# A change to a kernel

A Trainium2 kernel in Tile. Each change is traced through the code before it is run; then its result is given, and at the end why.

## The inputs

From the reference program:

~~~python
D_MODEL = 1024
BATCH = 1
SEQ = 512
DEPTH = 1
RET_HEADS = 4
RET_DK = 128
RET_DV = D_MODEL // RET_HEADS
GDN_HEADS = 4
GDN_DK = 128
GDN_DV = D_MODEL // GDN_HEADS
CHUNK = 64
CONV_K = 4
N_GROUPS = 4
EXPERTS_PER_GROUP = 4
TOP_K = 2
D_FF_EXPERT = 512
ROPE_BASE = 10000.0
NORM_EPS = 1e-6
L2_EPS = 1e-6
N_MOD = 6
RET_QK = RET_HEADS * RET_DK
RET_V = RET_HEADS * RET_DV
GDN_QK = GDN_HEADS * GDN_DK
GDN_V = GDN_HEADS * GDN_DV
IN_WIDTHS = (RET_QK, RET_QK, RET_V, RET_V, GDN_QK, GDN_QK, GDN_V, GDN_V, GDN_HEADS, GDN_HEADS, D_MODEL, D_MODEL)
D_IN = sum(IN_WIDTHS)
F32 = jnp.float32
kernel_name = 'hybrid_retention_gdn_hmoe_block'
_drawn_inputs = setup_inputs
def setup_inputs(seed: int = 0) -> dict:
    key = jax.random.key(seed)
    ks = jax.random.split(key, 20)
    L, G, E, F = DEPTH, N_GROUPS, EXPERTS_PER_GROUP, D_FF_EXPERT
    def nrm(k, shape, scale):
        return jax.random.normal(k, shape, F32) * scale
    dt = jnp.exp(jax.random.uniform(ks[8], (L, GDN_HEADS), F32, math.log(1e-3), math.log(1e-1)))
    return {
        'x': nrm(ks[0], (BATCH, SEQ, D_MODEL), 1.0),
        'c': nrm(ks[1], (BATCH, D_MODEL), 1.0),
        'mod_w': nrm(ks[2], (L, D_MODEL, N_MOD * D_MODEL), 0.5 * D_MODEL ** -0.5),
        'mod_b': nrm(ks[3], (L, N_MOD * D_MODEL), 0.02),
        'norm_mix_w': 1.0 + nrm(ks[4], (L, D_MODEL), 0.02),
        'w_in': nrm(ks[5], (L, D_MODEL, D_IN), D_MODEL ** -0.5),
        'gdn_conv_w': nrm(ks[6], (L, CONV_K, 2 * GDN_QK + GDN_V), CONV_K ** -0.5),
        'gdn_a_log': jnp.log(jax.random.uniform(ks[7], (L, GDN_HEADS), F32, 1.0, 16.0)),
        'gdn_dt_bias': dt + jnp.log(-jnp.expm1(-dt)),
        'gdn_norm_w': 1.0 + nrm(ks[9], (L, GDN_DV), 0.02),
        'w_out': nrm(ks[10], (L, D_MODEL, D_MODEL), D_MODEL ** -0.5),
        'norm_ffn_w': 1.0 + nrm(ks[11], (L, D_MODEL), 0.02),
        'w_group': nrm(ks[12], (L, D_MODEL, G), D_MODEL ** -0.5),
        'b_group': nrm(ks[13], (L, G), 0.01),
        'w_router': nrm(ks[14], (L, D_MODEL, G * E), D_MODEL ** -0.5),
        'b_router': nrm(ks[15], (L, G, E), 0.01),
        'w_gate': nrm(ks[16], (L, G, E, D_MODEL, F), D_MODEL ** -0.5),
        'w_up': nrm(ks[17], (L, G, E, D_MODEL, F), D_MODEL ** -0.5),
        'w_down': nrm(ks[18], (L, G, E, F, D_MODEL), F ** -0.5),
        'norm_out_w': 1.0 + nrm(ks[19], (D_MODEL,), 0.02),
    }
def setup_inputs(seed=0):
    import zlib
    import numpy as np
    out = dict(_drawn_inputs(seed))
    spreads = {}
    factors = {'mod_b': 2.874,
     'norm_mix_w': 6.74,
     'gdn_norm_w': 8.0,
     'norm_ffn_w': 5.133,
     'b_group': 8.0,
     'b_router': 56.727,
     'norm_out_w': 7.823}
    for name, (base, spread) in spreads.items():
        noise = np.random.default_rng([zlib.crc32(name.encode()), seed]).standard_normal(out[name].shape)
        drawn = base * np.exp(spread * noise) if base else spread * noise
        out[name] = jnp.asarray(drawn.astype(out[name].dtype))
    for name, factor in factors.items():
        out[name] = (out[name] * factor).astype(out[name].dtype)
    return out
~~~

## The kernel

This version passes the check below. Parts that the changes do not touch are left out, as marked.

~~~python
import math
from contextlib import ExitStack
import numpy as np
import concourse.bass as bass
import concourse.tile as tile
from concourse import mybir
from concourse._compat import with_exitstack
F32 = mybir.dt.float32
FR = mybir.dt.float32r
I32 = mybir.dt.int32
AF = mybir.ActivationFunctionType
ALU = mybir.AluOpType
AX = mybir.AxisListType
PSUM = bass.MemoryType.PSUM
P = 128
D = 1024
# ... lines 17 to 24 left out
NE = 16
# ... lines 26 to 32 left out
LB = 16
RQ, RK, RV, RG, GQ, GK, GV, GZ, GA, GB, GTA, GTB = 0, 512, 1024, 2048, 3072, 3584, 4096, 5120, 6144, 6148, 6152, 7176
EO = [g * 4 + i for i in range(4) for g in range(4)]
NOV = 7
EC = 5
NY = NE - 2
def _constants():
    j = np.arange(P)[:, None]
    i = np.arange(P)[None, :]
    parts = [
# ... lines 43 to 48 left out
    for b in LEVELS:
        parts.append((j // (2 * b) == i // (2 * b)) & (j // b % 2 == 0) & (i // b % 2 == 1))
    sq = np.concatenate([np.asarray(p, np.float64) for p in parts], axis=1)
# ... lines 52 to 58 left out
    for h in range(H):
        lg = math.log(1.0 - 2.0 ** (-5.0 - h))
        dec.append(np.where(rel >= 0, np.exp(np.maximum(rel, 0.0) * lg), 0.0) * DK ** -0.5)
# ... lines 62 to 64 left out
    rt[:, 4:20] = np.arange(NE) * CAP
# ... lines 66 to 69 left out
class Side:
    def __init__(self):
        self.gens = []
    def add(self, g):
        self.gens.append(g)
    def step(self, n=1):
        for _ in range(n):
            for _ in range(len(self.gens)):
                g = self.gens.pop(0)
# ... lines 79 to 82 left out
                self.gens.append(g)
# ... lines 84 to 87 left out
    def each(self):
        for g in list(self.gens):
# ... lines 90 to 95 left out
def body(ctx, tc, x, c, mod_w, mod_b, norm_mix_w, w_in, gdn_conv_w, gdn_a_log, gdn_dt_bias, gdn_norm_w, w_out,
         norm_ffn_w, w_group, b_group, w_router, b_router, w_gate, w_up, w_down, norm_out_w, c_sq, c_ret, c_rt, out):
    nc = tc.nc
    act, dve, pe, pool, sp = nc.scalar, nc.vector, nc.tensor, nc.gpsimd, nc.sync
# ... lines 100 to 104 left out
    cp = ctx.enter_context(tc.tile_pool(name="cp", bufs=1))
# ... lines 106 to 108 left out
    dram = ctx.enter_context(tc.tile_pool(name="dram", bufs=1, space=bass.MemoryType.DRAM))
    mrows = dram.tile([4, D], F32, name="mrows")
    il = dram.tile([NE * CAP, 1], I32, name="il")
# ... lines 112 to 118 left out
    tmp = ctx.enter_context(tc.tile_pool(name="tmp", bufs=2))
    rl_free, hi_free, lo_free = [], [], []
# ... lines 121 to 123 left out
    def more_raw(*slots):
        for i in slots:
            rl_free.append(slot(i, [P, 2048], F32, f"raw{i}"))
    def more_parts(*slots):
        for i, j in slots:
            hi_free.append(slot(i, [P, 2048], FR, f"hi{i}"))
            lo_free.append(slot(j, [P, 2048], FR, f"lo{j}"))
            slot_of[id(hi_free[-1])] = i
# ... lines 132 to 135 left out
    def rsqrt(o, i, mul, add):
        n = o.shape[1]
        xx = tmp.tile([P, 32], F32, tag="nx", name="nx", bufs=3)[:, :n]
        yy = tmp.tile([P, 32], F32, tag="ny", name="ny", bufs=3)[:, :n]
        aa = tmp.tile([P, 32], F32, tag="na", name="na", bufs=3)[:, :n]
        dve.tensor_scalar(out=xx, in0=i, scalar1=mul, scalar2=add, op0=ALU.mult, op1=ALU.add)
        dve.tensor_scalar(out=aa.bitcast(I32), in0=xx.bitcast(I32), scalar1=1, scalar2=None,
# ... lines 143 to 145 left out
        for it in range(3):
            dve.tensor_tensor(out=aa, in0=yy, in1=yy, op=ALU.mult)
            dve.scalar_tensor_tensor(out=aa, in0=aa, scalar=-0.5, in1=xx, op0=ALU.mult, op1=ALU.mult)
# ... lines 149 to 152 left out
    sp.dma_start(out=crow, in_=c[0].rearrange("(p k) -> p k", k=KB))
    vec = cp.tile([P, P], F32, tag="vec", name="vec")
    xt = None
    sp.dma_start(out=sq2, in_=sqv[:, 0:2])
    sp.dma_start(out=vec[0:48], in_=mod_b[0].rearrange("(r q) -> r q", q=P))
    sp.dma_start(out=vec[48:56], in_=norm_mix_w[0].rearrange("(r q) -> r q", q=P))
    sp.dma_start(out=vec[56:64], in_=norm_ffn_w[0].rearrange("(r q) -> r q", q=P))
    sp.dma_start(out=vec[64:128], in_=gdn_conv_w[0].rearrange("i (r q) -> (i r) q", q=P))
# ... lines 161 to 176 left out
    for t in range(NT):
        sp.dma_start(out=xt[:, t], in_=xv[:, t])
    cols = cp.tile([P, P], F32, tag="cols", name="cols")
    pc = pst("pc")
    pe.transpose(out=pc[:, :P], in_=vec, identity=ident)
    dve.tensor_copy(out=cols, in_=pc[:, :P])
    cs = cp.tile([P, KB], F32, name="cs")
    act.activation(out=cs, in_=crow, func=AF.Sigmoid)
    dve.tensor_tensor(out=cs, in0=cs, in1=crow, op=ALU.mult)
    csx = ep.tile([P, KB, 32], F32, name="csx")
    dve.tensor_copy(out=csx, in_=cs.unsqueeze(2).to_broadcast([P, KB, 32]))
    one32 = ep.tile([P, 1], F32, name="one32")
    pool.memset(one32, 1.0 / 32)
    items = []
    for q in range(4):
        for v in (1, 0):
            items.append(mw[:, :, v * D + q * 256: v * D + (q + 1) * 256])
    wblocks = []
    for kind, c0, n in (("T", RQ, 4), ("N", RV, 4), ("T", GQ, 8)):
        if c0 == GQ:
            wblocks.append(("G", GA))
        wblocks += [(kind, c0 + 256 * b) for b in range(n)]
    for c0 in (RG, GTA, GZ, GTB):
        wblocks += [("N", c0 + 256 * b) for b in range(4)]
    wg = w_gate[0].rearrange("g e d f -> (g e) d f")
    wu = w_up[0].rearrange("g e d f -> (g e) d f")
    wd = w_down[0].rearrange("g e f d -> (g e) f d")
    order = []
# ... lines 205 to 212 stand in the diff
    pos = [0]
    def flat(t, n):
        return t.rearrange("p (k n) -> p k n", n=n)
    def load():
        while pos[0] < len(seq):
            k, i = seq[pos[0]]
            if k == "m" and i < 7:
                t = slot((11, 12, 13, 14, 15, 16, 2)[i], [P, 2048], F32, f"mod{i}")
            elif rl_free:
                t = rl_free.pop(0)
            else:
                return
            pos[0] += 1
            loaded[k, i] = t
            if k == "m":
                src = items[i]
            elif k == "w":
                kind, c0 = wblocks[i]
                src = win[:, :, c0:c0 + (8 if kind == "G" else 256)]
            elif k == "o":
                src = wout[:, :, i * 256:(i + 1) * 256]
            elif k == "g":
                gn = flat(t, D)
                sp.dma_start(out=gn[:, 0], in_=mrows[3:4].to_broadcast([P, D]))
                sp.dma_start(out=gn[:, 1], in_=norm_out_w.unsqueeze(0).to_broadcast([P, D]))
                continue
            elif k == "t":
                sp.dma_start(out=flat(t, D), in_=hd[2 * i * P:(2 * i + 2) * P].rearrange("(j p) d -> p j d", p=P))
                continue
            elif i < 4:
                src = (wg, wu)[i // 2][EO[k]].rearrange("(k p) f -> p k f", p=P)[:, (i % 2) * 4:(i % 2) * 4 + 4]
            else:
                src = wd[EO[k]].rearrange("(k p) n -> p k n", p=P)[:, :, (i - 4) * 512:(i - 3) * 512]
            sp.dma_start(out=flat(t, 256)[:, :, :src.shape[2]] if src.shape[1] == KB else flat(t, 512), in_=src)
    def split(key, ks=(0, 2048), n=256, n0=256, eng=None, what="hl"):
        if key not in parts:
            parts[key] = (hi_free.pop(0), lo_free.pop(0))
        r = loaded[key]
        hi, lo, rw = (flat(t, n)[:, ks[0] // n:ks[1] // n, :n0] for t in (*parts[key], r))
        if "h" in what:
            act.copy(out=hi, in_=rw)
        if "l" not in what:
            return
        (eng or dve).tensor_tensor(out=lo, in0=rw, in1=hi.bitcast(F32), op=ALU.subtract)
        if ks[1] == 2048:
            free_raw(key)
# ... lines 259 to 268 stand in the diff
    def release(key):
        hi, lo = parts.pop(key)
        hi_free.append(hi)
        lo_free.append(lo)
    load()
    crv = c_ret.rearrange("p (m q) -> p m q", q=S)
    xT = ep.tile([P, KB, S], F32, name="xT")
    pts = [pst("xtp") if k < 6 else ps_m.tile([P, 512], F32, tag="m", name="xtp") for k in range(KB)]
    ss = cp.tile([P, NT], F32, name="ss")
    junk = rmp.tile([P, D], F32, tag="rawm", name="junk", bufs=2)
    for t in range(NT):
        for k in range(KB):
            pe.transpose(out=pts[k][:, t * P:(t + 1) * P], in_=xt[:, t, k * P:(k + 1) * P], identity=ident)
        act.activation(out=junk, in_=xt[:, t], func=AF.Square, accum_out=ss[:, t:t + 1])
    for k in range(KB):
        act.copy(out=xT[:, k], in_=pts[k])
    rstd = cp.tile([P, NT], F32, name="rstd")
    rsqrt(rstd, ss, 1.0 / D, EPS)
    diag = ep.tile([P, NT, P], F32, name="diag")
    for t in range(NT):
        dve.tensor_scalar(out=diag[:, t], in0=ident, scalar1=rstd[:, t:t + 1], scalar2=None, op0=ALU.mult)
    pt = pst("rrow")
    pe.matmul(pt, lhsT=ones, rhs=diag.rearrange("p t q -> p (t q)"), start=True, stop=True)
    rrow = ep.tile([P, S], F32, name="rrow")
    act.copy(out=rrow, in_=pt)
# ... lines 294 to 301 left out
    def sums(qt):
        pr = pst("mpr")
        for i in (2 * qt, 2 * qt + 1):
            r = flat(loaded["m", i], 256)
# ... lines 306 to 312 left out
        act.copy(out=mrow, in_=pr)
# ... lines 314 to 318 left out
    def modulate(qt):
        mp = mps[qt]
        kk = slice(qt * 2, qt * 2 + 2)
# ... lines 322 to 325 left out
        for k in range(qt * 2, qt * 2 + 2):
            act.activation(out=xT[:, k], in_=xT[:, k], func=AF.Identity, scale=sc[:, k:k + 1], bias=sh[:, k:k + 1])
            act.copy(out=xh[k // 4][:, k % 4], in_=xT[:, k])
    def lower(qt):
        for k in range(qt * 2, qt * 2 + 2):
            h, l = (x_[k // 4][:, k % 4] for x_ in (xh, xl))
            dve.tensor_tensor(out=l, in0=xT[:, k], in1=h.bitcast(F32), op=ALU.subtract)
# ... lines 333 to 363 left out
    rows_.append(sums(1))
# ... lines 365 to 370 left out
    rows_.append(sums(2))
# ... lines 372 to 377 left out
    rows_.append(sums(3))
# ... lines 379 to 388 left out
    sp.dma_start(out=cossin, in_=crv[:, 0:2])
# ... lines 390 to 413 left out
    def mod_gen(fills):
        def fetch(i):
            r = rmp.tile([P, KB, P], F32, tag="rawm", name="rawm", bufs=2)
            pool.dma_start(out=r, in_=mw[:, :, (16 + i) * P:(17 + i) * P])
            return r
# ... lines 419 to 424 left out
        nxt = fetch(0)
        for i in range(4 * KB):
            r = nxt
            for _ in range(5 if state.get("slow") else 3):
# ... lines 429 to 431 left out
            if i + 1 < 4 * KB:
                nxt = fetch(i + 1)
# ... lines 434 to 437 left out
        for _ in range(4):
# ... lines 439 to 446 left out
        act.copy(out=row, in_=pt[:4 * KB, :P])
        pool.dma_start(out=mrows.rearrange("v (q p) -> (v q) p", p=P), in_=row)
        done["mods"] = True
    def fill_gen():
        bad = tm.tile([P, P], F32, tag="macc", name="bad")
        pool.memset(bad, float(BADROW))
        badi = tm.tile([NE * 4, P], I32, tag="macc", name="badi")
        pool.tensor_copy(out=badi, in_=bad[:NE * 4])
# ... lines 455 to 457 left out
        for b in range(2 * NT):
            yield
            sp.dma_start(out=yg[b * P:(b + 1) * P].rearrange("p (r q) -> p r q", q=DV),
                           in_=zero.unsqueeze(1).to_broadcast([P, D // DV, DV]))
        for i in range(NT):
            yield
            sp.dma_start(out=whole(dt_[i]), in_=zero[:, :P].unsqueeze(1).to_broadcast([P, H, P]))
# ... lines 465 to 468 left out
    def rope(h2, pt):
        sw = tm.tile([P, S], F32, tag="t0", name="sw")
        act.copy(out=sw[0:64], in_=pt[64:128])
        act.copy(out=sw[64:128], in_=pt[0:64])
# ... lines 473 to 475 left out
    def ret_gen():
# ... lines 477 to 490 left out
        def out(h, i):
            if i % 2 == 0:
                pos_.setdefault(h, []).append(pst("ro"))
# ... lines 494 to 497 left out
        def evac(h, i):
# ... lines 499 to 501 left out
            act.copy(out=rv[i][:, :, h * DV:(h + 1) * DV], in_=po.rearrange("p (t q) -> p t q", t=2))
# ... lines 503 to 514 left out
        for _ in range(2):
# ... lines 516 to 537 left out
    def gab_gen(pg):
        g8 = tm.tile([8, S], F32, tag="t0", name="g8")
        act.copy(out=g8, in_=pg[:8])
# ... lines 541 to 554 left out
        dve.scalar_tensor_tensor(out=nz, in0=u, scalar=-1.0, in1=nz, op0=ALU.add, op1=ALU.subtract)
        dve.reciprocal(out=u, in_=u)
        dve.tensor_tensor(out=nz, in0=nz, in1=u, op=ALU.mult)
        dve.tensor_tensor(out=lu, in0=lu, in1=nz, op=ALU.subtract)
# ... lines 559 to 561 left out
        for _ in range(4):
# ... lines 563 to 573 left out
        act.copy(out=gr, in_=pt[:NT * H, :P])
# ... lines 575 to 626 left out
    def triangles():
# ... lines 628 to 630 left out
        BX = rp.tile([P, H, S], F32, tag="decay", name="BX")
        B, X = (BX[:, i].rearrange("p (r c) -> p r c", c=LB)[:, :LB] for i in range(2))
# ... lines 633 to 635 left out
        pool.memset(X, 0.0)
        pool.memset(X.rearrange("p r c -> p (r c)")[:, ::LB + 1], 1.0)
        for _ in range(6):
            yield
        for c in range(NT):
            for h in range(H):
                hs = slice(h * P, (h + 1) * P)
                dve.scalar_tensor_tensor(out=pre[:, NT + c, hs], in0=pre[:, c, hs], scalar=gcum[:, c, h:h + 1],
                                         in1=mmax, op0=ALU.subtract, op1=ALU.max)
# ... lines 645 to 647 left out
        for c in range(NT + 2):
# ... lines 649 to 654 left out
            if c < NT:
                A = pre[:, NT + c]
                for h in range(H):
                    hs = slice(h * P, (h + 1) * P)
                    dve.scalar_tensor_tensor(out=A[:, hs], in0=pk[:, hs], scalar=brr[:, c, h:h + 1], in1=A[:, hs],
                                             op0=ALU.mult, op1=ALU.mult)
            if 1 <= c <= NT:
                sp.dma_start(out=whole(da[c - 1]), in_=h4(pre[:, NT + c - 1]))
            if c >= 2:
                sp.dma_start(out=B[(c - 2) * P // NT:(c - 1) * P // NT], in_=diagonal(da[c - 2]))
        for c in range(LB - 1):
# ... lines 666 to 670 left out
            sub.tensor_tensor(out=t_, in0=B[:, c + 1:, c:c + 1].to_broadcast(to),
                              in1=X[:, c:c + 1, :c + 1].to_broadcast(to), op=ALU.mult)
            sub.tensor_tensor(out=X[:, c + 1:, :c + 1], in0=X[:, c + 1:, :c + 1], in1=t_, op=ALU.subtract)
        for _ in range(8):
            yield
        state["subs"] = False
        for c in range(NT):
            sp.dma_start(out=diagonal(dt_[c]), in_=X[c * P // NT:(c + 1) * P // NT])
        yield
    def gdn_gen(ch, up):
        cs_ = slice(ch * P, (ch + 1) * P)
# ... lines 682 to 684 left out
        sp.dma_start(out=h4(T), in_=whole(dt_[ch]))
        sp.dma_start(out=h4(A), in_=whole(da[ch]))
        sp.dma_start(out=h4(pr), in_=gcd[ch * H:(ch + 1) * H].unsqueeze(0).to_broadcast([P, H, P]))
        for _ in range(4):
# ... lines 689 to 694 left out
        act.copy(out=Q, in_=pt)
# ... lines 696 to 699 left out
        dve.tensor_tensor(out=kgs, in0=gl, in1=gcum[:, ch], op=ALU.subtract)
# ... lines 701 to 711 left out
        def queries():
            for h in range(H):
                hs = slice(h * P, (h + 1) * P)
                dve.scalar_tensor_tensor(out=E2[:, hs], in0=pr[:, hs], scalar=gcum[:, ch, h:h + 1], in1=mmin,
                                         op0=ALU.subtract, op1=ALU.min)
# ... lines 717 to 726 left out
        for li in range(len(LEVELS)):
# ... lines 728 to 746 left out
            for h in range(H):
                hs = slice(h * P, (h + 1) * P)
                pe.matmul(pq[:, h * 64:(h + 1) * 64], lhsT=T[:, hs], rhs=cut(Y[:, hs], 1), start=True, stop=True)
            pt = pst("pt")[:, :H * 64]
            for h in range(H):
                hs = slice(h * P, (h + 1) * P)
                pe.matmul(pt[:, h * 64:(h + 1) * 64], lhsT=Y[:, hs], rhs=cut(T[:, hs], 0), start=True, stop=True)
            dve.tensor_tensor(out=cut(Q, 1), in0=cut(Q, 1), in1=pq.rearrange("p (n b) -> p n b", b=b),
                              op=ALU.subtract)
            dve.tensor_tensor(out=cut(T, 0), in0=cut(T, 0), in1=pt.rearrange("p (n b) -> p n b", b=b),
                              op=ALU.subtract)
        yield
        py = pst("py")[:64, :H * 64]
# ... lines 760 to 763 left out
        act.copy(out=Y, in_=py)
# ... lines 765 to 770 left out
        dve.tensor_tensor(out=q64, in0=q64, in1=h4(pq), op=ALU.subtract)
        yield
        if ch:
            pw = pst("pw")
            for h in range(H):
                hs = slice(h * P, (h + 1) * P)
                pe.matmul(pw[:, hs], lhsT=kbg[:, hs], rhs=Q[:, hs], start=True, stop=True)
# ... lines 778 to 785 left out
        for h in range(H):
            hs = slice(h * P, (h + 1) * P)
            o = pvs[h // 2][:, (h % 2) * DV:(h % 2 + 1) * DV]
            pe.matmul(o, lhsT=Q[:, hs], rhs=gv[ch // 2][:, ch % 2, h * DV:(h + 1) * DV], start=True, stop=(ch == 0))
            if ch:
                pe.matmul(o, lhsT=wn[:, hs], rhs=state["S"][:, h * DV:(h + 1) * DV], start=False, stop=True)
        act.copy(out=vns[0], in_=pvs[0])
# ... lines 793 to 795 left out
        if ch + 1 < NT:
            S1 = up.tile([P, 1024], F32, tag="S", name="S", bufs=2)
            pds = [pst("pd0"), pst("pd1")]
            for h in range(H):
                hs = slice(h * P, (h + 1) * P)
                pe.matmul(pds[h // 2][:, (h % 2) * DV:(h % 2 + 1) * DV], lhsT=kg[:, hs],
                          rhs=vn[h], start=True, stop=True)
            if ch == 0:
                act.copy(out=S1[:, :512], in_=pds[0])
                dve.tensor_copy(out=S1[:, 512:], in_=pds[1])
            else:
                for h in range(H):
                    vs = slice(h * DV, (h + 1) * DV)
# ... lines 809 to 815 left out
        for h in range(H):
            hs = slice(h * P, (h + 1) * P)
# ... lines 818 to 820 left out
            pe.matmul(o, lhsT=E2[:, hs], rhs=vn[h], start=(ch == 0), stop=True)
        yield
        st = tm.tile([P, 8], F32, tag="st", name="st", bufs=3)
        for h in range(H):
            po = pos_[h // 2][:, (h % 2) * DV:(h % 2 + 1) * DV]
            sumsq(po, st[:, h:h + 1])
            act.copy(out=gv[ch // 2][:, ch % 2, h * DV:(h + 1) * DV], in_=po)
# ... lines 828 to 861 left out
    def xT_half(src, half, evac, m=False):
        pt = ps_m.tile([P, 512], F32, tag="m", name="xrt") if m else pst("xrt")
        for k in range(4):
            kk = half * 4 + k
            pe.transpose(out=pt[:, k * P:(k + 1) * P], in_=src[:, kk * P:(kk + 1) * P], identity=ident)
# ... lines 867 to 869 left out
    def logits(o, t_, half, last=False):
        for k in range(4):
            pe.matmul(o, lhsT=t_[:, k], rhs=W["wr"][:, half * 4 + k], start=(half == 0 and k == 0),
                      stop=(last and half == 1 and k == 3))
    def rows_gen():
# ... lines 875 to 879 left out
        for _ in range(8):
# ... lines 881 to 883 left out
        for _ in range(3):
# ... lines 885 to 890 left out
    def m_half(t, half):
# ... lines 892 to 899 left out
        act.copy(out=o, in_=p3)
        dve.tensor_tensor(out=l, in0=p3, in1=o.bitcast(F32), op=ALU.subtract)
# ... lines 902 to 909 left out
    def gate(c0, tp, pt):
# ... lines 911 to 924 left out
        if base == GTB:
            unmerged.append((tp, o))
# ... lines 927 to 938 left out
    for b, (kind, c0) in enumerate(wblocks):
# ... lines 940 to 943 left out
        if kind == "G":
# ... lines 945 to 954 left out
            release(("w", b))
            continue
        for g in range(2):
# ... lines 958 to 966 left out
            for n, (o, l, r, st, sp__) in enumerate(seqm):
                pe.matmul(o, lhsT=l, rhs=r, start=st, stop=sp__)
                if (n + 1) % piece == 0:
                    if nxt:
                        for hw in nxt.pop(0):
# ... lines 972 to 980 left out
            if kind == "T":
                cb = (c0 + g * P)
                if cb < RV:
                    if b == 0 and g:
                        release(("w", 0))
# ... lines 986 to 993 left out
            elif RV <= c0 < RG:
                act.copy(out=rv[g][:, :, c0 - RV:c0 - RV + 256], in_=pt.rearrange("p (t q) -> p t q", t=2))
            else:
# ... lines 997 to 999 left out
                if c0 == GZ and g == 0:
# ... lines 1001 to 1004 left out
                    gz += [rmp.tile([P, D], F32, tag="rawm", name="gz", bufs=2) for _ in range(2)]
# ... lines 1006 to 1014 left out
                for tp, o in list(unmerged):
# ... lines 1016 to 1022 left out
        if b:
            release(("w", b))
# ... lines 1025 to 1052 left out
    M = cp.tile([P, NT, NE], F32, name="M")
    comb = cp.tile([P, NT, 2], F32, name="comb")
    slots_ = cp.tile([P, NT, 2], I32, name="slots")
    OHs = cp.tile([P, NT, 2, NE], F32, name="OHs")
    posa = cp.tile([P, NT, NE], F32, name="posa")
# ... lines 1058 to 1064 left out
    def stats(t, half, py):
        hs = slice(half * 512, (half + 1) * 512)
        dve.tensor_tensor(out=xf[t][:, hs], in0=py, in1=grow[:, hs], op=ALU.mult)
        dve.tensor_tensor(out=hb[t][:, hs], in0=hb[t][:, hs], in1=xf[t][:, hs], op=ALU.add)
        j = W["pp"].tile([P, 512], F32, tag="junk", name="junk", bufs=1)
        act.activation(out=j, in_=hb[t][:, hs], func=AF.Square, accum_out=ssq[:, t, half:half + 1])
        dve.tensor_tensor(out=xf[t][:, hs], in0=hb[t][:, hs], in1=Srow[:, hs], op=ALU.mult)
# ... lines 1072 to 1083 left out
    def routes(t0, n):
        nm = f"{t0}"
        T = slice(t0, t0 + n)
# ... lines 1087 to 1094 left out
        for i in range(2):
# ... lines 1096 to 1100 left out
            dve.tensor_reduce(out=m, in_=u, axis=AX.X, op=ALU.max)
            dve.tensor_tensor(out=w, in0=u, in1=bcast(m, 5 * n, 4), op=ALU.is_equal)
            dve.tensor_tensor(out=w, in0=w, in1=r5, op=ALU.mult)
            dve.tensor_reduce(out=m4, in_=w, axis=AX.X, op=ALU.max)
            dve.tensor_tensor(out=oh, in0=w, in1=bcast(m4, 5 * n, 4), op=ALU.is_equal)
            ms.append(m.rearrange("p (t s) -> p t s", s=5))
            ohs.append(oh)
# ... lines 1108 to 1113 left out
        def weights():
# ... lines 1115 to 1117 left out
            dve.tensor_tensor(out=d, in0=ms[1][:, :, 1:5], in1=ms[0][:, :, 1:5], op=ALU.subtract)
# ... lines 1119 to 1121 left out
            dve.tensor_reduce(out=x5[:, :, 4:5], in_=d, axis=AX.X, op=ALU.add)
            yield
            dve.tensor_tensor(out=x5[:, :, 0:4], in0=lg[:, :, 0:4], in1=ms[0][:, :, 0:1].to_broadcast([P, n, 4]),
                              op=ALU.subtract)
# ... lines 1126 to 1129 left out
            dve.tensor_reduce(out=gs, in_=e5[:, :, 0:4], axis=AX.X, op=ALU.add)
# ... lines 1131 to 1144 left out
    def places(t0, n):
        T = slice(t0, t0 + n)
        dve.tensor_copy(out=posa[:, T], in_=ppos[:, t0 * NE:(t0 + n) * NE].rearrange("p (t e) -> p t e", e=NE))
# ... lines 1148 to 1151 left out
    def slots(t0, n):
        T = slice(t0, t0 + n)
        nm = f"{t0}"
        pd, sd, d2 = lt([P, n, NE], "pd" + nm), lt([P, n, 2, NE], "sd" + nm), lt([P, n, 2], "d2" + nm)
        dve.tensor_tensor(out=pd, in0=posa[:, T], in1=ebase.unsqueeze(1).to_broadcast([P, n, NE]), op=ALU.add)
        dve.tensor_tensor(out=sd, in0=OHs[:, T], in1=pd.unsqueeze(2).to_broadcast([P, n, 2, NE]), op=ALU.mult)
        dve.tensor_reduce(out=d2, in_=sd, axis=AX.X, op=ALU.add)
        dve.tensor_copy(out=slots_[:, T], in_=d2)
        for t in range(t0, t0 + n):
            for i in range(2):
                pool.memset(spacer, 0.0)
                scatters.append(pool.indirect_dma_start(
                    out=il, out_offset=bass.IndirectOffsetOnAxis(ap=slots_[:, t, i:i + 1], axis=0),
# ... lines 1165 to 1167 left out
    def split_upper():
        key = order[nsplit[0] + len(held_back)]
        for h in (0, 1):
            split(key, (h * 1024, h * 1024 + 1024), 512, 512, what="h")
        held_back.append(key)
    def split_next(n=1, half=None, eng=None):
        for _ in range(n):
            if held_back:
                key = held_back.pop(0)
                for h in (0, 1):
                    split(key, (h * 1024, h * 1024 + 1024), 512, 512, what="l")
                nsplit[0] += 1
                continue
            if nsplit[0] < len(order) and (hi_free or half) and order[nsplit[0]] in loaded:
                for h in (0, 1) if half is None else (half,):
                    split(order[nsplit[0]], (h * 1024, h * 1024 + 1024), 512, 512, eng)
                nsplit[0] += half != 0
            else:
                assert pos[0] >= len(seq) - 3 and nsplit[0] >= len(order) - 1
    Mc = cp.tile([P, NT, NE], F32, name="Mc")
    ppos = ps_m.tile([P, 512], F32, tag="m", name="pos")
    pcn = ppos[:, NT * NE:(NT + 1) * NE]
    xts = {}
    L = NT - 1
    def turn(t, half, first_):
        if first_:
            xts[t] = xT_half(xf[t], half, act.copy, t == L)
        else:
            logits(pl[:, t * 20:(t + 1) * 20], xts[t], half, True)
    for t in range(NT):
        py = [pst("py") for _ in range(2)]
        for q in range(4):
# ... lines 1200 to 1208 left out
            if t == L:
                release(("o", q))
            if q == 0 and t == 0:
                m_half(1, 1)
            elif q < 2 and 0 < t < L:
                m_half(t + 1, q)
                if t + 1 == L and q == 1:
                    more_parts((11, 12))
                    split_next()
# ... lines 1218 to 1235 left out
    pe.matmul(ppos[:, :L * NE], lhsT=stri, rhs=M[:, :L].rearrange("p t e -> p (t e)"), start=True, stop=False,
              skip_group_check=True)
    pe.matmul(ppos[:, NE:NT * NE], lhsT=ones, rhs=Mc[:, 1:].rearrange("p t e -> p (t e)"), start=False, stop=False,
# ... lines 1239 to 1248 left out
    pse = [pst("xe") for _ in range(4)]
# ... lines 1250 to 1263 left out
    for o, l in ((ppos[:, L * NE:NT * NE], stri), (pcn, ones)):
# ... lines 1265 to 1268 left out
    cnt = cp.tile([P, NE], F32, name="cnt")
# ... lines 1270 to 1272 left out
    for i in range(len(scatters)):
        for j in range(i):
            tc.declare_no_dep(scatters[i].ins, scatters[j].ins, reason="rows of different slots")
    mix.close()
    ilr = cp.tile([NE * 4, P], I32, tag="cols", name="ilr")
    em = ctx.enter_context(tc.tile_pool(name="em", bufs=1))
    rows = cp.tile([P, NE * 4], I32, name="rows")
    toks = cp.tile([P, NE * 4], I32, name="toks")
    rowsf = cp.tile([P, NE * 4], F32, name="rowsf")
    ovn = cp.tile([P, 1 + NOV], F32, name="ovn")
    ovi = cp.tile([1, 1 + NOV], I32, name="ovi")
    ovrow = cp.tile([P, NOV], I32, name="ovrow")
    ovtok = cp.tile([P, NOV], I32, name="ovtok")
    def slot_rows():
        dve.tensor_copy(out=ilf, in_=ilr)
        pt = ps_m.tile([P, 512], F32, tag="m", name="il")
        pe.transpose(out=pt[:, :NE * 4], in_=ilf, identity=ident[:NE * 4, :NE * 4])
        dve.tensor_copy(out=rows, in_=pt[:, :NE * 4])
        dve.tensor_copy(out=rowsf, in_=pt[:, :NE * 4])
        halve(toks, rows)
    def halve(o, i):
        dve.tensor_scalar(out=o, in0=i, scalar1=1, scalar2=None, op0=ALU.arith_shift_right)
    def more_blocks():
        n = NE * 3
        thr = em.tile([P, 3], F32, name="thr")
        F = em.tile([P, n], F32, name="ovf")
        I = [em.tile([P, 32 + n], F32, name=f"ovs{i}") for i in range(2)]
        E, T = (em.tile([P, NOV, n], F32, name=n_) for n_ in ("ove", "ovt"))
# ... lines 1301 to 1304 left out
        dve.tensor_tensor(out=F3, in0=cnt.unsqueeze(2).to_broadcast([P, NE, 3]),
                          in1=thr.unsqueeze(1).to_broadcast([P, NE, 3]), op=ALU.is_gt)
# ... lines 1307 to 1310 left out
        to = [P, NOV, n]
        dve.tensor_tensor(out=E, in0=I[0][:, 32:].unsqueeze(1).to_broadcast(to),
                          in1=iota[:, 1:1 + NOV].unsqueeze(2).to_broadcast(to), op=ALU.is_equal)
        dve.tensor_tensor(out=E, in0=E, in1=F.unsqueeze(1).to_broadcast(to), op=ALU.mult)
        E4, T4 = (t.rearrange("p i (e b) -> p i e b", b=3) for t in (E, T))
        to = [P, NOV, NE, 3]
        dve.tensor_tensor(out=T4, in0=E4, in1=eord.unsqueeze(1).unsqueeze(3).to_broadcast(to), op=ALU.mult)
        dve.tensor_copy(out=ovn[:, 0:1], in_=I[0][:, 31 + n:])
        dve.tensor_reduce(out=ovn[:, 1:], in_=T, axis=AX.X, op=ALU.add)
        dve.tensor_copy(out=ovi, in_=ovn[0:1])
        r4 = rowsf.rearrange("p (e b) -> p e b", b=4)[:, :, 1:]
        dve.tensor_tensor(out=T4, in0=E4, in1=r4.unsqueeze(1).to_broadcast(to), op=ALU.mult)
        dve.tensor_reduce(out=ovn[:, 1:], in_=T, axis=AX.X, op=ALU.add)
        dve.tensor_copy(out=ovrow, in_=ovn[:, 1:])
        halve(ovtok, ovrow)
    banks = {n: pst(n) for n in ("gu0", "gu1")}
    banks.update(zip(("xe", "xe2", "ht", "ht2"), pse))
    def fresh(name):
        if name in banks:
            return banks[name]
        if name.startswith("py"):
            return ps_m.tile([P, 512], F32, tag="m", name=name)
        shape, dt, bufs = {"xth": ([P, KB, P], FR, 1), "xtl": ([P, KB, P], FR, 1),
                           "hh": ([P, 512], F32, 2), "th": ([P, 4, P], FR, 2),
                           "tl": ([P, 4, P], FR, 2), "ys": ([P, D], F32, 1)}[name]
        return em.tile(shape, dt, tag=name, name=name, bufs=bufs)
    def x_load(at, X):
        pool.indirect_dma_start(out=X, out_offset=None, in_=xfd, in_offset=bass.IndirectOffsetOnAxis(ap=at, axis=0),
                                bounds_check=S - 1, oob_is_err=False)
    def x_parts(pts, xx):
        for i, p3 in enumerate(pts):
            n = KB // len(pts)
            half, o = i * n // 4, slice(i * n % 4, i * n % 4 + n)
            act.copy(out=xx[0][half][:, o], in_=p3)
            dve.tensor_tensor(out=xx[1][half][:, o], in0=p3, in1=xx[0][half][:, o].bitcast(F32), op=ALU.subtract)
        return xx
    def halves(t):
        return t[:, 0:4], t[:, 4:8]
    def x_prep(X, al=fresh):
        pts = []
        for half in range(2):
            pt = al(("xe", "xe2")[half])
            for k in range(4):
                kk = half * 4 + k
                pe.transpose(out=pt[:, k * P:(k + 1) * P], in_=X[:, kk * P:(kk + 1) * P], identity=ident)
            pts.append(pt.rearrange("p (k q) -> p k q", k=4))
        return x_parts(pts, [halves(al(n)) for n in ("xth", "xtl")])
    def x_first(e):
        if e == 0:
            xx = [[fresh(n) for _ in range(2)] for n in ("th", "tl")]
        else:
            x1 = em.tile([P, 2, KB, P], FR, tag="rawl", name="x1")
            xx = [halves(x1[:, i]) for i in range(2)]
        return x_parts([p.rearrange("p (k e q) -> p k e q", e=2, q=P)[:, :, e] for p in pse], xx)
    def gate_up(e, xx, hh, between=None, al=fresh):
        pgu = []
        for m in range(2):
            pt = al(f"gu{m}")
            for k in range(KB):
                j = m * 2 + k // 4
                hi_lo = two((e, j), 512)
                for i, (a, w) in enumerate(PASSES):
                    pe.matmul(pt, lhsT=xx[a][k // 4][:, k % 4], rhs=hi_lo[w][:, k % 4],
                              start=(k == 0 and i == 0), stop=(k == KB - 1 and i == 2))
                if between and k % 4 == 3:
                    between(j)
            pgu.append(pt)
        act.activation(out=hh, in_=pgu[0], func=AF.Silu)
        dve.tensor_tensor(out=hh, in0=hh, in1=pgu[1], op=ALU.mult)
    def h_prep(hh, al=fresh):
        th, tl, pt = al("th"), al("tl"), al("ht")
        for k in range(4):
            pe.transpose(out=pt[:, k * P:(k + 1) * P], in_=hh[:, k * P:(k + 1) * P], identity=ident)
        p3 = pt.rearrange("p (k q) -> p k q", k=4)
        act.copy(out=th, in_=p3)
        dve.tensor_tensor(out=tl, in0=p3, in1=th.bitcast(F32), op=ALU.subtract)
        return th, tl
    def down(e, tt, q, o, al=fresh, wt=None):
        pt = al(f"py{q}")
        hi_lo = two((e, 4 + q), 512)
        for k in range(4):
            for i, (a, w) in enumerate(PASSES):
                pe.matmul(pt, lhsT=tt[a][:, k], rhs=hi_lo[w][:, k],
                          start=(k == 0 and i == 0), stop=(k == 3 and i == 2))
        if e == "ov" or e < NY:
            return lambda: act.copy(out=o, in_=pt)
        g = flat(loaded["g", 0], D)[:, 0, q * 512:(q + 1) * 512]
        if wt is not None:
            return lambda: dve.scalar_tensor_tensor(out=o, in0=pt, scalar=wt, in1=g, op0=ALU.mult, op1=ALU.mult)
        return lambda: dve.tensor_tensor(out=o, in0=pt, in1=g, op=ALU.mult)
# ... lines 1401 to 1453 stand in the diff
            hi_free.append(hi)
            lo_free.append(lo)
        rl_free.extend(reserved)
        reserved.clear()
        load()
    xx = x_first(0)
    ilf = cp.tile([NE * 4, P], F32, tag="vec", name="ilf")
    X, X2 = (em.tile([P, D], F32, name=n) for n in ("X", "X2"))
    for t in (X, X2):
        pool.memset(t, 0.0)
    pool.dma_start(out=ilr, in_=il.rearrange("(r q) o -> r (q o)", q=P))
    more_parts((13, 14))
    rl_free += [em.tile([P, 2048], F32, name=f"rawe{i}") for i in range(RE - 1)]
    load()
    tts, yb, spread, hbs = {}, {}, {}, {}
    wsl = em.tile([P, 2], F32, name="wsl")
    def slot_sel(j):
        return X2[:, j * 512:(j + 1) * 512].rearrange("p (t q) -> p t q", t=NT)
    def last_slots(j):
        sw, pt, pw = slot_sel(j), banks["ht2"], fresh("py0")
        for t in range(NT):
            pe.transpose(out=pt[:, t * P:(t + 1) * P], in_=sw[:, t], identity=ident)
        for t in range(NT):
            pe.matmul(pw[:, :1], lhsT=sw[:, t], rhs=cwl[:, t, j:j + 1], start=(t == 0), stop=(t == NT - 1))
        act.copy(out=selT[j], in_=pt.rearrange("p (t q) -> p t q", t=NT))
        dve.tensor_copy(out=wsl[:, j:j + 1], in_=pw[:, :1])
    def spread_parts(j, ys):
        t = flat(hi_free.pop(0), D)
        for q in range(2):
            qs = slice(q * 512, (q + 1) * 512)
            act.copy(out=t[:, 0, qs], in_=ys[:, qs])
            dve.tensor_tensor(out=t[:, 1, qs], in0=ys[:, qs], in1=t[:, 0, qs].bitcast(F32), op=ALU.subtract)
# ... lines 1486 to 1490 left out
    def y_rows(t):
        if not rl_free:
            more_raw(slot_of[id(hi_free.pop(0))])
        yb[t] = flat(rl_free.pop(0), D)
        sp.dma_start(out=yb[t], in_=yg[2 * t * P:2 * (t + 1) * P].rearrange("(p i) d -> p i d", i=2))
    def scale_rows(t):
        y0 = yb[t][:, 0]
        act.activation(out=y0, in_=y0, func=AF.Copy, scale=comb[:, t, 0:1])
    def add_rows(t):
        y0, y1 = (yb[t][:, i] for i in range(2))
        dve.scalar_tensor_tensor(out=y0, in0=y1, scalar=comb[:, t, 1:2], in1=y0, op0=ALU.mult, op1=ALU.add)
        yield
        dve.tensor_tensor(out=y0, in0=y0, in1=gn[:, 0], op=ALU.mult)
        yield
        dve.tensor_tensor(out=hbs[t], in0=hbs[t], in1=y0, op=ALU.add)
        yield
    def all_rows(ts):
        for t in ts:
            yield from add_rows(t)
    selT = []
    ws_gen = []
    for e in range(NE):
        last = e == NE - 1
# ... lines 1514 to 1521 stand in the diff
            if e == 1 and j == 0:
                slot_rows()
                x_load(toks[:, 8:9], X)
            if e == 2 and j == 0:
                more_blocks()
            if e == NE - 1 and j < 2:
                last_slots(j)
            if e == NE - 1 and j >= 2:
                y_rows(j - 1)
        if e == 0:
            split_next()
            xx1 = x_first(1)
            split_next(4)
        if last:
            assert pos[0] == len(seq)
            gn = flat(loaded["g", 0], D)
            for i in range(2):
# ... lines 1539 to 1550 stand in the diff
                for t in range(NT):
                    dve.tensor_scalar(out=slot_sel(j)[:, t], in0=iota, scalar1=posa[:, t, NY + j:NY + j + 1],
# ... lines 1553 to 1558 stand in the diff
                x_load(toks[:, (e + 2) * 4:(e + 2) * 4 + 1], X)
# ... lines 1560 to 1566 stand in the diff
            if last:
                scale_rows(0)
                adds = all_rows(range(NT))
                next(adds)
# ... lines 1571 to 1584 stand in the diff
                y_store(rows[:, (e - 1) * 4:(e - 1) * 4 + 1], ys)
            else:
                spread_parts(0, ys)
                y_rows(3)
                for t in range(1, NT):
# ... lines 1590 to 1597 stand in the diff
    ys = fresh("ys")
    ev = [down(e, tts[e], q, ys[:, q * 512:(q + 1) * 512], wt=wsl[:, 1:2]) for q in range(2)]
    pf = {}
    tq = [(t, q) for t in range(NT) for q in range(2)]
    for t, q in tq[:6]:
        pf[t, q] = list(banks.values())[2 * t + q]
        spread_rows(0, t, q, pf[t, q])
    for q in range(2):
        ev[q]()
    for _ in adds:
        pass
    for t, q in tq:
        if t == NT - 1:
            pf[t, q] = ps_m.tile([P, 512], F32, tag="m", name="pf")
            spread_rows(0, t, q, pf[t, q])
        pe.matmul(pf[t, q], lhsT=selT[1][:, t].bitcast(F32), rhs=ys[:, q * 512:(q + 1) * 512], start=False, stop=True)
    fs = em.tile([P, 2 * NT], F32, name="fs")
    fr = em.tile([P, NT], F32, name="fr")
    for t, q in tq:
        h = hbs[t][:, q * 512:(q + 1) * 512]
        dve.tensor_tensor(out=h, in0=h, in1=pf[t, q], op=ALU.add)
        j = em.tile([P, 512], F32, tag="hh", name="junk", bufs=2)
        act.activation(out=j, in_=h, func=AF.Square, accum_out=fs[:, 2 * t + q:2 * t + q + 1])
        if t < 2:
# ... lines 1622 to 1625 left out
    for t in range(NT):
# ... lines 1627 to 1631 left out
        sp.dma_start(out=out[0, t * P:(t + 1) * P], in_=h)
# ... lines 1633 to 1635 left out
def kernel(**inputs):
# ... lines 1637 to 1644 left out
    for name in _INS + list(consts):
        a = _np.ascontiguousarray(consts[name] if name in consts else inputs[name])
        arrays[f"in_{name}_dram"] = a
        args.append(nc.dram_tensor(f"in_{name}_dram", a.shape, _mybir.dt.from_np(a.dtype), kind="ExternalInput").ap())
    for i, (shape, dtype) in enumerate(_OUTS):
        dt = _mybir.dt.from_np(_np.dtype(dtype))
        args.append(nc.dram_tensor(f"out_{i}_dram", shape, dt, kind="ExternalOutput").ap())
# ... lines 1652 to 1656 left out
~~~

## The check

Each version is built for the chip and then run in the instruction-level simulator with its race detector on. The run must end, and the outputs must be finite and agree with the reference within bounds. A version can fail by a data race, a semaphore race, a deadlock, NaN or inf, wrong values, a read of memory that it has not written, or a refusal by the build. The simulator fills memory that was never written with NaN and refuses most reads of bytes that still belong to an earlier tile. Tile gives a tile its slot at its first write; tiles of one tag take their slots in the order in which the code first writes them, while other ready work may be reordered; a deadlock over slots is found when the kernel is built. The race detector takes semaphore waits and drains, with what follows from them, as order. Queue order serves between TensorE's matmuls and transposes, except in the row-tile case below; on another engine it does not order a compute instruction's write after an earlier compute instruction's read, whatever the distance. It also counts as data races, when nothing orders them, two engines on one PSUM bank and 32-partition quadrant, reads included; two matmuls from different row tiles of one tiling mode into one bank and quadrant; and two Pool instructions in which different Q7 cores both read or both write the same 16 partitions, the cores being counted from each operand's start partition. A wait on an engine's compute instruction covers its earlier compute instructions. Most reads of SBUF or PSUM bytes last written under another tensor's name are refused, padding included.

## Change 1, to the kernel above

~~~diff
--- before.py
+++ after.py
@@ -205,8 +205,10 @@
     for e in range(NE + 1):
         if e < NE:
             order += [(e, j) for j in range(4)]
-        if e:
+        if e and e != EC + 1:
             order += [(e - 1, 4), (e - 1, 5)]
+        if e == EC:
+            order += [(e, 4), (e, 5)]
     seq = [("w", 0)] + [("m", i) for i in range(4)] + [("w", 1)] + [("m", i) for i in range(4, 8)]
     seq += [("w", b) for b in range(2, len(wblocks))] + [("o", q) for q in range(4)] + order + [("g", 0)] + [("t", i) for i in range(2)]
     loaded, parts = {}, {}
@@ -259,10 +261,12 @@
     def two(key, n):
         return [flat(t, n) for t in parts[key]]
     reserved, reserve = [], [0]
+    ov = {}
     def free_raw(key):
         t = loaded.pop(key)
         if len(reserved) < reserve[0]:
             reserved.append(t)
+            ov["fetch"](0, len(reserved) - 1)
         else:
             rl_free.append(t)
         load()
@@ -1401,53 +1405,61 @@
     def y_store(at, y):
         pool.indirect_dma_start(out=yg, in_=y, in_offset=None, bounds_check=2 * S - 1, oob_is_err=False,
                                 out_offset=bass.IndirectOffsetOnAxis(ap=at, axis=0))
-    def more():
-        kept = {}
-        def al(name):
-            if name not in kept:
-                kept[name] = fresh(name)
-            return kept[name]
-        _, (nov,) = nc.values_load_multi_w_load_instructions(ovi[:, 0:1], min_val=0, max_val=NOV)
-        _, which = nc.values_load_multi_w_load_instructions(ovi[:, 1:], engines=[mybir.EngineType.SP], min_val=0, max_val=NE - 1)
-        raws, held = list(reserved), [(hi_free.pop(0), lo_free.pop(0)) for _ in range(4)]
+    def ov_fetch(i, j):
+        t, ev = reserved[(6 * i + j) % 4], ov["which"][i]
+        if j < 4:
+            src = (wg, wu)[j // 2][bass.ds(ev, 1)].rearrange("o (k p) f -> p (o k) f", p=P)[:, (j % 2) * 4:(j % 2) * 4 + 4]
+        else:
+            src = wd[bass.ds(ev, 1)].rearrange("o (k p) n -> p (o k) n", p=P)[:, :, (j - 4) * 512:(j - 3) * 512]
+        sp.dma_start(out=flat(t, 512), in_=src)
+    def ov_part(i, j):
+        n = (6 * i + j) % 4
+        if i == 0 and j < 4:
+            held.append((hi_free.pop(0), lo_free.pop(0)))
+        hi, lo = parts["ov", j] = held[n]
+        for h in range(2):
+            hs = slice(h * 1024, h * 1024 + 1024)
+            act.copy(out=hi[:, hs], in_=reserved[n][:, hs])
+            dve.tensor_tensor(out=lo[:, hs], in0=reserved[n][:, hs], in1=hi[:, hs].bitcast(F32), op=ALU.subtract)
+        if j < 2:
+            ov_fetch(i, j + 4)
+    held, kept = [], {}
+    def al(name):
+        if name not in kept:
+            kept[name] = fresh(name)
+        return kept[name]
+    def ov_values():
+        _, (ov["n"],) = nc.values_load_multi_w_load_instructions(ovi[:, 0:1], min_val=0, max_val=NOV)
+        _, ov["which"] = nc.values_load_multi_w_load_instructions(ovi[:, 1:], engines=[mybir.EngineType.SP], min_val=0,
+                                                                  max_val=NE - 1)
+        ov["fetch"] = ov_fetch
         x_load(ovtok[:, 0:1], X2)
-        def block(i):
-            ev = which[i]
-            rw = []
-            def fetch(j):
-                t = raws[j % len(raws)]
-                if j < 4:
-                    src = (wg, wu)[j // 2][bass.ds(ev, 1)].rearrange("o (k p) f -> p (o k) f", p=P)[:, (j % 2) * 4:(j % 2) * 4 + 4]
-                else:
-                    src = wd[bass.ds(ev, 1)].rearrange("o (k p) n -> p (o k) n", p=P)[:, :, (j - 4) * 512:(j - 3) * 512]
-                sp.dma_start(out=flat(t, 512), in_=src)
-                rw.append(t)
-            def part(j):
-                hi, lo = parts["ov", j] = held[j % 4]
-                for h in range(2):
-                    hs = slice(h * 1024, h * 1024 + 1024)
-                    act.copy(out=hi[:, hs], in_=rw[j][:, hs])
-                    dve.tensor_tensor(out=lo[:, hs], in0=rw[j][:, hs], in1=hi[:, hs].bitcast(F32), op=ALU.subtract)
-                if j + len(raws) < 6:
-                    fetch(j + len(raws))
-            for j in range(len(raws)):
-                fetch(j)
-            xx = x_prep(X2, al)
+    def more(xx):
+        nov = ov["n"]
+        def block(i, xx):
+            hh, ys = al("hh"), al("ys")
+            gate_up("ov", xx, hh, lambda j: ov_part(i, j + 4) if j < 2 else None, al)
             if i + 1 < NOV:
-                x_load(ovtok[:, i + 1:i + 2], X2)
-            for j in range(4):
-                part(j)
-            hh, ys = al("hh"), al("ys")
-            gate_up("ov", xx, hh, lambda j: part(j + 4) if j < 2 else None, al)
+                with tc.If(nov > i + 1):
+                    for j in range(4):
+                        ov_fetch(i + 1, j)
+                    xx = x_prep(X2, al)
+                    if i + 2 < NOV:
+                        x_load(ovtok[:, i + 2:i + 3], X2)
+                    for j in range(2):
+                        ov_part(i + 1, j)
             tt = h_prep(hh, al)
             for q in range(2):
                 down("ov", tt, q, ys[:, q * 512:(q + 1) * 512], al)()
             y_store(ovrow[:, i:i + 1], ys)
             if i + 1 < NOV:
                 with tc.If(nov > i + 1):
-                    block(i + 1)
+                    for j in range(2, 4):
+                        ov_part(i + 1, j)
+                    block(i + 1, xx)
         with tc.If(nov > 0):
-            block(0)
+            x_load(ovtok[:, 1:2], X2)
+            block(0, xx)
         for j in range(6):
             parts.pop(("ov", j))
         for hi, lo in held:
@@ -1514,8 +1526,10 @@
         hh = fresh("hh")
         def after(j, e=e):
             release((e, j))
-            if j < (3 if e != EC else 0):
+            if j < (3 if e != EC else 2):
                 split_next()
+            if e == EC and j >= 2:
+                ov_part(0, j - 2)
             for _ in range(2):
                 if ws_gen and next(ws_gen[0], "end") == "end":
                     ws_gen.pop(0)
@@ -1539,12 +1553,12 @@
                 for j in range(2):
                     hbs[2 * i + j] = flat(loaded["t", i], D)[:, j]
             y_rows(0)
-        reserve[0] = 4 if e == EC - 1 else 0
+        reserve[0] = 0
+        if e == EC - 1:
+            ov_values()
+            reserve[0] = 4
         gate_up(e, xx, hh, after)
-        if e == EC:
-            more()
-            split_next(4)
-        elif not last:
+        if not last and e != EC:
             split_next()
         if e == NY:
             for j in range(2):
@@ -1553,6 +1567,8 @@
                                       scalar2=M[:, t, NY + j:NY + j + 1], op0=ALU.is_equal, op1=ALU.mult)
         if e == 0:
             xx = xx1
+        elif e == EC:
+            xx = x_prep(X2, al)
         elif not last:
             xx = x_prep(X)
             if e + 2 < NE:
@@ -1560,7 +1576,7 @@
             if e == 1:
                 rl_free.append(em.tile([P, 2048], F32, tag="rawl", name="rawl"))
                 load()
-        if e:
+        if e and e != EC + 1:
             ys = fresh("ys")
             w = wsl[:, e - 1 - NY:e - NY] if e - 1 >= NY else None
             ev = down(e - 1, tts[e - 1], 0, ys[:, :512], wt=w)
@@ -1571,14 +1587,16 @@
                 next(adds)
             ev()
             release((e - 1, 4))
-            if not last:
+            if e == EC:
+                ov_part(0, 2)
+            elif not last:
                 split_next()
         tts[e] = h_prep(hh)
         if last:
             next(adds)
         if e == 2:
             ws_gen += [w012, w3]
-        if e:
+        if e and e != EC + 1:
             down(e - 1, tts[e - 1], 1, ys[:, 512:], wt=w)()
             release((e - 1, 5))
             if w is None:
@@ -1590,8 +1608,20 @@
                     scale_rows(t)
                 for _ in range(3):
                     next(adds)
-            if not last:
+            if e == EC:
+                ov_part(0, 3)
+            elif not last:
                 split_next()
+        if e == EC:
+            for q in range(2):
+                down(e, tts[e], q, X2[:, q * 512:(q + 1) * 512])()
+                release((e, 4 + q))
+                split_next()
+            y_store(rows[:, e * 4:e * 4 + 1], X2)
+            more(xx)
+            split_next(4)
+            xx = x_prep(X)
+            x_load(toks[:, (e + 2) * 4:(e + 2) * 4 + 1], X)
         if e == NY:
             selT += halves(em.tile([P, KB, P], FR, tag="X", name="selT"))
     e = NE - 1
~~~

### Trace

1. Hunks, in order.
- `order`: pairs (5,4),(5,5) move from the e=6 turn to the e=5 turn.
- `free_raw`: a reserved raw gets `ov["fetch"](0, ...)` at once.
- `more` is split into `ov_fetch`, `ov_part`, `ov_values` and `more(xx)`. These touch four `reserved` raws, four `held` hi/lo pairs, X2, and the `kept` tiles xth, xtl, hh, th, tl, ys and py.
- `after`: at e=5, j<2 splits and j>=2 calls `ov_part(0, j-2)`.
- `ov_values()` runs before `gate_up` of e=4, and the post-gate split is dropped at e=5.
- `xx = x_prep(X2, al)` at e=5; the down phase is skipped at e=6.
- e=5 runs its own downs into X2, stores, calls `more(xx)`, then `split_next(4)` and `x_prep(X)`.

2. Does `order` still cover all keys? At e=5 it adds (5,0..3), (4,4),(4,5), (5,4),(5,5); at e=6 only (6,0..3); at e=7 (7,0..3),(6,4),(6,5). The total is 96, as before, and every key occurs once. Uses follow the same order: e=5 consumes (5,0..3), (4,4), (4,5), then (5,4), (5,5).

3. Hi/lo pairs at e=5. `after` releases four: two are split into, and two go to `held` by `ov_part(0,0)` and `(0,1)`. Releases of (4,4) and (4,5) feed `held[2]` and `held[3]`. Releases of (5,4),(5,5) feed two `split_next`. `more` returns four, then `split_next(4)`. That is eight releases and eight splits, so `hi_free.pop(0)` never meets an empty list. At e=6: four releases, 3+1 splits. Balanced.

4. Are (5,4) and (5,5) split before use? Indices in `order`: (5,0)=28, (4,4)=32, (5,4)=34, (5,5)=35. With N pairs in flight, `nsplit` is 28+N on entry and 30+N before `down(5,...,0)`; index 34 needs N of at least 5. The printed lines give four ("o", q) pairs, all live together until t == L, plus `more_parts((11, 12))` and `more_parts((13, 14))`: six. The five splits at e=0 after the one at (11,12) agree with six. So `nsplit` is 36 there, and both keys are in `parts`.

5. Raws. `reserve[0] = 4` stands during e=4, whose six splits give the first four raws to `reserved`. The fifth split already needed another loaded raw in the passing order, so there are at least five. Each later split returns its raw to `rl_free` and calls `load()`, so a circulating raw keeps the next key in `loaded`. At e=5, `reserve[0] = 0` makes `len(reserved) < 0` false, so nothing else is reserved. The `assert` in `split_next` does not fail.

6. Who sets `ov["fetch"]` and `ov["which"]`? `ov_values()` sets both before `reserve[0] = 4`, so the first `free_raw` in `gate_up(4)` finds them. `ovi`, `ovtok` and `ovrow` are written in `more_blocks()` at e=2, j=0. With no overflow the reduction yields expert 0 and row 0, in range, so unconditional fetches read `wg[0]` and X2 takes token 0. `nov` is loaded for all engines, as before.

7. Slot arithmetic, `n = (6*i + j) % 4`.
- i=0: j=0..5 gives 0,1,2,3,0,1.
- i=1: 2,3,0,1,2,3.
- i=6, the last: the same as i=0.

Part 4 is fetched into the raw that part 0 has just left, inside `ov_part` by `if j < 2: ov_fetch(i, j + 4)`, and is split at `between(0)` into the pair of part 0, whose matmuls are issued by then. Part 5 likewise.

8. Does the early work for block 1 overwrite operands of block 0's downs? Those use `parts["ov",4]`=held[0] and `parts["ov",5]`=held[1]. The first inner If runs `ov_part(1,0)` and `(1,1)`, writing held[2] and held[3], last read in block 0's gate/up. Parts 2 and 3 write held[0] and held[1] in the second If, after the downs. The keys "ov",0 and 1 are rebound, 4 and 5 not. The four `ov_fetch(1, j)` go to raws 2,3,0,1, all consumed in block 0. `ov_part(1,0)` then refills raw 2 with part 4. Correct for every i by the same shift of two.

9. X2. Memset, then `x_load(ovtok[:, 0:1], X2)` at e=4, transposed by `x_prep(X2, al)` at e=5, overwritten as the output of expert 5, stored by `y_store(rows[:, e * 4:...], X2)`, reloaded in `If(nov > 0)` with block 1's tokens, transposed in `If(nov > 1)`, and reloaded with `ovtok[:, i + 2:i + 3]`. Is a row skipped by the bounds check unwritten? It keeps finite older contents of the same tile, and its output row is out of bounds for `yg`. The DMA reads are asynchronous; the Trainium skill says a completion semaphore is the order a DMA gives, and Tile puts such waits on each access of X2.

10. X. At e=4, X is prepared for expert 5 and reloaded for expert 6. At e=5 the `elif e == EC` arm leaves it alone; after `more`, `x_prep(X)` gives expert 6 and the load takes `toks[:, 28:29]`, expert 7. At e=6, `x_prep(X)` yields 7. No expert is shifted.

11. Slots of tags. xth/xtl, one buffer: expert 5's tile is last read in `gate_up(5)`; the kept tile follows and is last read in `more`; the next is written after it. hh: expert 5, kept, expert 6 over two buffers. th/tl: tts[4], tts[5], kept, tts[6]; tts[4] is finished by the second down. ys: expert 4's tile, kept ys, then e=7's; expert 5 uses X2, so the single buffer has no overlapping lifetimes. The py tiles are evacuated at once. No cycle appears.

12. PSUM. `x_prep(X2, al)` uses xe/xe2; `gate_up("ov")` uses gu0/gu1, whose readers for expert 5 are the Silu and the product. Two engines on one bank are ordered by Tile's bank tracking. `act.copy` evacuates py to SBUF; `tensor_tensor` takes one PSUM input at most in these lines. Legal.

13. The skipped down at e=6: `ys`, `ev` and `w` are used only within the guarded blocks, and (5,4),(5,5) are already released. At e=7, `tts[6]` and keys (6,4),(6,5) exist. `y_store(rows[:, 20:21])` has replaced the omitted store. The cleanup pops ("ov",0..5), all set during tracing, and returns four pairs and four raws.

14. Weighing: the riskiest new access is the next block's split into `held[(6*i+6)%4]` before the current downs; the offset of two keeps it clear of parts 4 and 5. Remaining doubt lies in the pair count behind left-out lines and in register-addressed DMAs now standing outside an If. The printed lines show no fault, and a pass is forecast.

Verdict before the run: it passes the check (chance of passing: 77 in 100).

### Result

The version passed the check. It also gave the right result on a Trainium2 chip.

## Why change 1 passed

A near version deadlocked:

~~~text
DeadlockException: Deadlock detected!
Tile xth_6930 (needed by I-6917, BassTileConditionalBlock from kernel.py::1443) is waiting for a slot of tag 'xth' (without tag= or offset=, a tile's tag is its name) of pool 'em' (bufs=1); all of that tag's slots are held by xth_6758.
If the tiles on a line above must be live at the same time, raise bufs= for their tag or give some of them another tag.
  line 1682, in kernel: with _tile.TileContext(nc) as tc:
~~~

From that version to this one:

~~~diff
--- before.py
+++ after.py
@@ -1424,5 +1424,9 @@
         if j < 2:
             ov_fetch(i, j + 4)
-    held = []
+    held, kept = [], {}
+    def al(name):
+        if name not in kept:
+            kept[name] = fresh(name)
+        return kept[name]
     def ov_values():
         _, (ov["n"],) = nc.values_load_multi_w_load_instructions(ovi[:, 0:1], min_val=0, max_val=NOV)
@@ -1432,9 +1436,5 @@
         x_load(ovtok[:, 0:1], X2)
     def more(xx):
-        kept, nov = {}, ov["n"]
-        def al(name):
-            if name not in kept:
-                kept[name] = fresh(name)
-            return kept[name]
+        nov = ov["n"]
         def block(i, xx):
             hh, ys = al("hh"), al("ys")
@@ -1569,5 +1569,5 @@
             xx = xx1
         elif e == EC:
-            xx = x_prep(X2)
+            xx = x_prep(X2, al)
         elif not last:
             xx = x_prep(X)
~~~

The tightest place is tag `xth`, which has one buffer. `xx = x_prep(X2, al)` now prepares block 0's tokens ahead of `more(xx)`. Inside `with tc.If(nov > 0)`, `gate_up("ov", xx, ...)` reads them, and the inner `with tc.If(nov > i + 1)` runs `x_prep(X2, al)` for block 1.

The passing version keeps `kept` and `al` outside `more`. The early call writes the kept `xth` and `xtl` before the conditional, and every later block rewrites those same two tiles, so the conditional asks for no new `xth` slot.

In the near version `x_prep(X2)` took a `fresh` tile, and `more` began with an empty `kept`. The inner call therefore created a second `xth`, first written inside the conditional. The message says `BassTileConditionalBlock` needs `xth_6930` while `xth_6758` holds the only slot. That holder is likely the early tile. Its last readers, block 0's matmuls, lie ahead of that inner conditional, inside the outer `with tc.If(nov > 0)`, which Tile schedules as one discrete unit. The outer unit would have to run to its end to free the slot that the inner conditional, inside it, needs in order to start.

The deciding rule, the slot wait, comes from the message, together with Tile's handling of `If`. `xtl` has the same shape; the message does not name it. The kernel before the change made and read block tiles inside the conditional, with no early tile outstanding.

The trace in hindsight. The forecast was right. Step 11 decides it: the kept `xth`/`xtl` follows expert 5's tile and stays in use through `more`. It never tested that the conditional is one scheduling unit, or why the early call must use `al`, and step 14 ranked the `held` rotation as riskiest instead. Step 4's six pairs (four "all live together" plus two added) and step 5's "at least five" raws lean on left-out lines. The pass settles that, on the run inputs, the pair and raw supply and the register-addressed fetches outside an If work, on the chip too. How many overflow blocks ran is not shown.

To carry over. When a tile's preparation is moved ahead of a Tile `If` whose body reads it and prepares the next one under a one-buffer tag, check that both use the same tile object, because a new tile inside the block would wait on a slot that the block itself must free.
